# A change to a kernel

A Trainium2 kernel in raw Bass. Each change is traced through the code before it is run; then its result is given, and at the end why.

## The inputs

From the reference program:

~~~python
D_MODEL = 1024
BATCH = 1
SEQ = 256
DEPTH = 2
N_MIXERS = 4
GROUP_WIDTH = D_MODEL // N_MIXERS
HEADS = 4
HEAD_DIM = GROUP_WIDTH // HEADS
CONV_WIDTH = 3
SGU_CHUNK = 128
GLA_KEY_DIM = HEAD_DIM // 2
GLA_GATE_RANK = 16
GLA_GATE_NORMALIZER = 16.0
LA_CHUNK = 16
D_FF = 2816
N_EXPERTS = 8
TOP_K = 2
D_FF_EXPERT = 3584
N_MOD = 6
N_DENSE_LAYERS = (DEPTH + 1) // 2
N_MOE_LAYERS = DEPTH // 2
EPS = 1e-6
PROJ_SIZES = (
    GROUP_WIDTH, GROUP_WIDTH, GROUP_WIDTH,
    GROUP_WIDTH, GROUP_WIDTH,
    HEADS * GLA_KEY_DIM, HEADS * GLA_KEY_DIM, GROUP_WIDTH,
    GLA_GATE_RANK, GROUP_WIDTH,
    GROUP_WIDTH, GROUP_WIDTH, GROUP_WIDTH, GROUP_WIDTH,
)
IN_PROJ_WIDTH = sum(PROJ_SIZES)
N_EVEN = (DEPTH + 1) // 2
N_ODD = DEPTH // 2
RMS_EPS = 1e-6
GDN_HEADS = 4
GDN_DK = 128
GDN_DV = 128
GDN_QK_W = GDN_HEADS * GDN_DK
GDN_V_W = GDN_HEADS * GDN_DV
GDN_CONV = 4
GDN_CHUNK = 64
POOL_WINDOWS = (2, 4, 8, 16)
POOL_GROUPS = len(POOL_WINDOWS)
POOL_GROUP_W = 128
ATT_DH = 128
def setup_inputs(seed=0):
    out = dict(first_inputs(seed))
    for name, value in second_inputs(seed + 1).items():
        if name != "x":
            out[name + "_2"] = value
    return out
def setup_inputs(seed=0):
    import zlib
    import numpy as np
    out = dict(_drawn_inputs(seed))
    spreads = {}
    factors = {'norm_mix_g': 2.978,
     'norm_ffn_g': 3.814,
     'final_norm_g': 2.713,
     'sgu_norm_g': 8.0,
     'sgu_b': 8.0,
     'gla_b_gate': 6.918,
     'gla_norm_g': 8.0,
     'hgrn_lower_bounds': 5.284,
     'hgrn_norm_g': 8.0,
     'ada_b_2': 3.76,
     'norm_mix_2': 8.0,
     'norm_ffn_2': 6.972,
     'gdn_norm_2': 8.0,
     'pool_scale_2': 2.834,
     'att_q_norm_2': 8.0,
     'att_k_norm_2': 21.583,
     'ffn_conv_b_2': 26.535}
    for name, (base, spread) in spreads.items():
        noise = np.random.default_rng([zlib.crc32(name.encode()), seed]).standard_normal(out[name].shape)
        drawn = base * np.exp(spread * noise) if base else spread * noise
        out[name] = jnp.asarray(drawn.astype(out[name].dtype))
    for name, factor in factors.items():
        out[name] = (out[name] * factor).astype(out[name].dtype)
    return out
~~~

## The kernel

This version passes the check below. Parts that the changes do not touch are left out, as marked.

~~~python
from contextlib import ExitStack
import concourse.bass as bass
import numpy as np
from concourse import mybir
F32 = mybir.dt.float32
F32R = mybir.dt.float32r
ALU = mybir.AluOpType
ACT = mybir.ActivationFunctionType
AX = mybir.AxisListType.X
P = 128
D = 1024
KD = D // P
T = 256
NT = T // P
EPS = 1e-6
SLOT = 2048
COLS = 256
RING = 6
MODS = 6 * KD
MOD_SLOTS = MODS * P // COLS
MOD_LEAD = 2 * KD * P // COLS
# ... lines 22 to 31 left out
LA = 16
NCH = T // LA
HEADS = 4
ATT_HEADS = 8
# ... lines 36 to 42 stand in the diff
GLOW_COLUMN = 1792
GDN_QKV, GDN_Z, GDN_POOL = 6, 2, 2
PLAN = ("first0", "first1", "even", "odd")
LAYER = {"first0": 0, "first1": 1, "even": 0, "odd": 1}
class Steps:
    def __init__(self, sem, names):
        self.sem, self.names, self.count = sem, names.split(), 0
    def step(self, name):
        assert self.names[self.count % len(self.names)] == name, (name, self.names[self.count % len(self.names)])
        self.count += 1
        return self.sem, 1
    def at(self, name, use):
        return self.sem, use * len(self.names) + self.names.index(name) + 1
# ... lines 56 to 61 left out
def stream_plan(plan):
    at, place = 0, {}
    def put(name, n):
        nonlocal at
        place[name] = at
# ... lines 67 to 83 left out
def constant_columns():
    r = np.arange(P)
    row, col = r[:, None], r[None, :]
    out = {
        "ident": (row == col), "ones": np.ones((P, P)), "half_ones": (row // 64 == col // 64),
# ... lines 89 to 95 stand in the diff
    for qt in range(NT):
        for dil in (1, 4, 16):
# ... lines 98 to 115 left out
    at, out = 0, {}
# ... lines 117 to 120 left out
def build_program(nc, x_in, params_in, consts_in, stream_in, out, plan=PLAN):
    place = stream_plan(plan)
# ... lines 123 to 125 left out
    firsts = [n for n, kind in enumerate(plan) if kind.startswith("first")]
    with ExitStack() as ctx:
        def sb(name, shape):
            return ctx.enter_context(nc.sbuf_tensor(name, shape, F32))
        def sem(name):
            return ctx.enter_context(nc.semaphore(name))
        def steps(name, names):
            return Steps(sem(name), names)
# ... lines 134 to 143 left out
        proj = sb("proj", shapes["proj"])
        ff_hid = sb("ff_hid", shapes["ff_hid"])
        work = sb("work", shapes["work"])
        ring_r, yT_r, ff_hid_r, work_r = (rounded[name] for name in ("ring", "yT", "ff_hid", "work"))
        pflat = proj[:, :, :, :].rearrange("p a b t -> p (a b t)")
# ... lines 149 to 154 stand in the diff
        mod = sb("mod", [P, 4 * MODS])
        cond = sb("cond", [P, 2, KD])
        rstd = sb("rstd", [P, T])
        gain = sb("gain", [P, KD])
        lbs = sb("lbs", [P, 2, 2, 2])
# ... lines 160 to 169 stand in the diff
        def param(name, layer=0, layers=1):
            a, n = param_at[name]
            n //= layers
            return params[:, a + layer * n:a + (layer + 1) * n]
        taken = [0]
        def take(n):
            taken[0] += n
            assert taken[0] <= work_n, taken[0]
            return work[:, taken[0] - n:taken[0]]
        gb = take(T)
        ge = take(4 * T).rearrange("p (a t) -> p a t", a=4)
        gz, gt = ge[:, 0, :], ge[:, 1, :]
        gk = take(2 * T).rearrange("p (a t) -> p a t", a=2)
        gdecay = take(NCH)
        gq = take(4 * T).rearrange("p (h t) -> p h t", h=4)
        gqe = take(4 * T).rearrange("p (h t) -> p h t", h=4)
        hb, hkey = take(2 * T), take(2 * T)
        he = take(4 * 2 * T).rearrange("p (a n) -> p a n", a=4)
# ... lines 188 to 207 stand in the diff
        used = [taken[0]]
        taken[0] = 0
# ... lines 210 to 296 left out
        proj_act = steps("proj_act", "p")
# ... lines 298 to 306 left out
        zero_pool = steps("zero_pool", "zero")
        lb_vec = steps("lb_vec", "max d sum inv lb om")
        lb_act = steps("lb_act", "exp")
        glow_pe = steps("glow_pe", "glow z")
        gla_act = steps("gla_act", "glow t1 ln exps gate")
# ... lines 312 to 322 stand in the diff
        sgu_pe = steps("sgu_pe", "mix")
        conv_vec = steps("conv_vec", "cv c0 c1 c2 y")
# ... lines 325 to 330 left out
        for r, (here, used) in enumerate(((weights_here, weights_used), (again_here, sem("again_used")))):
            passes.append(dict(
                here=here, used=used,
# ... lines 334 to 362 left out
        att_pe = {s: steps(f"att_pe_{s}", s) for s in ("ms", "scores", "turned", "out")}
        att_act = {s: steps(f"att_act_{s}", s) for s in ("sq", "root", "v", "exp", "turned", "out")}
        att_vec = {s: steps(f"att_vec_{s}", s) for s in ("rn", "qk", "logit", "top", "neg", "inv", "prob")}
# ... lines 366 to 398 left out
        proj_before = [sum({"first0": 12, "first1": 12, "even": 10, "odd": 0}[k] for k in plan[:n])
# ... lines 400 to 450 left out
        def _(sp):
# ... lines 452 to 493 left out
        def _(pool):
            def first_mixers(l):
# ... lines 496 to 498 left out
                    pool.wait_ge(params_here, 16)
                if n:
# ... lines 501 to 527 stand in the diff
                for j in range(4):
                    d, lag = poolb[j % 2], 2 ** j
# ... lines 530 to 540 left out
                last.then_inc(*gdn_pool.step("count"))
# ... lines 542 to 572 left out
        def _(act):
# ... lines 574 to 583 left out
            def norm(n, which):
# ... lines 585 to 587 left out
                for k in range(KD):
                    if u:
                        act.wait_ge(*x_ready(u, k))
                    act.activation(hT[:, k, :], xT[:, k, :], ACT.Square).then_inc(*norm_act.step(f"q{k}"))
                act.wait_ge(*norm_pe.at("sum", u))
                act.activation(rstd[:, :], bank(4, 0, T), ACT.Sqrt, bias=EPS, scale=1.0 / D)\
                   .then_inc(*norm_act.step("root"))
# ... lines 595 to 601 left out
            def load_modulation(m, group, blocks=range(MOD_GROUP)):
                act.wait_ge(mod_part, group * MOD_GROUP + (parts_before(m) - MOD_GROUP + blocks[-1] + 1))
                for b in blocks:
# ... lines 605 to 614 stand in the diff
                act.activation(e[:, 0, :], dist[:, 0, :], ACT.Exp, scale=scale)
                act.activation(e[:, 1, :], dist[:, 0, :], ACT.Exp, scale=-scale)
# ... lines 617 to 620 left out
            def first_mixers(l):
# ... lines 622 to 628 stand in the diff
                act.activation(hz, proj[:, HF, :, :].rearrange("p a t -> p (a t)"), ACT.Exp, scale=-1.0)\
                   .then_inc(*hgrn_act.step("e"))
# ... lines 631 to 642 stand in the diff
                last.then_inc(*sgu_act.step("sq"))
# ... lines 644 to 664 stand in the diff
                    last = act.activation(h_tok[:, b // 2, b % 2 * 512:b % 2 * 512 + 512], bank(b), ACT.Copy)
# ... lines 666 to 670 left out
                act.wait_ge(*moe_pe.at("rows", 0))
# ... lines 672 to 676 left out
                last.then_inc(*moe_act.step("rows"))
# ... lines 678 to 742 left out
            def even_mixers(n):
# ... lines 744 to 770 left out
                for m in range(8):
                    last = act.activation(vb[:, m * P:m * P + P], pair[:, m * P:m * P + P], ACT.Copy,
                                          scale=beta[:, m:m + 1])
# ... lines 774 to 913 left out
        def _(pe):
            def mm(o, a, b, start=True, stop=True):
                return pe.matmul(o, lhsT=a, rhs=b, start=start, stop=stop, skip_group_check=True)
# ... lines 917 to 919 left out
            def product(at, to, src, token_major=False, ready=None):
                arrive(at)
                w = slot_k(at)
                for t in range(2):
                    for k in range(KD):
                        if ready and t == 0:
                            ready(k)
                        a, b = w[:, k, t * P:t * P + P], src[:, k, :]
                        if token_major:
# ... lines 929 to 939 stand in the diff
                    mod_done[0] += 1
                    at = place["mod_rest"] + s
                    arrive(at)
                    for t in range(2):
                        for k in range(KD):
                            last = mm(bank(7, 2 * s + t, 2 * s + t + 1), slot_k(at)[:, k, t * P:t * P + P],
                                      cond_of(0)[:, k:k + 1], k == 0, k == KD - 1)
                    last.then_inc(weights_used, 1)
# ... lines 948 to 953 left out
            def norm(n, which):
                u = norms.index((n, which))
                for k in range(KD):
                    pe.wait_ge(*norm_act.at(f"q{k}", u))
                    last = mm(bank(4, 0, T), const("ones"), hT[:, k, :], k == 0, k == KD - 1)
# ... lines 959 to 971 stand in the diff
                        a = (tt * nf + f) * P
# ... lines 973 to 1024 stand in the diff
                    normed(n, 0, k)
# ... lines 1026 to 1035 stand in the diff
                    for vt in range(2):
# ... lines 1037 to 1050 stand in the diff
            def even_mixers(n):
                for tt in range(NT):
# ... lines 1053 to 1174 left out
                def values_of(u):
                    hp, h, qt = u // 4, u // 2 % 2, u % 2
                    pe.wait_ge(*att_act["turned"].at("turned", u))
                    if u % 4 == 0:
                        pe.wait_ge(*att_act["v"].at("v", 3 * hp + 2))
                    if u:
                        pe.wait_ge(*att_act["out"].at("out", u - 1))
                    blocks = ATT_GROUPS * (qt + 1)
                    for b in range(blocks):
                        g, kt = b // (qt + 1), b % (qt + 1)
                        last = mm(bank(3, 0, P), vtok[:, hp % 2, g, kt, h * P:h * P + P], probT[:, u % 2, b, :],
                                  b == 0, b == blocks - 1)
                    last.then_inc(*att_pe["out"].step("out"))
# ... lines 1188 to 1424 left out
        def _(dve):
            def tt(o, a, b, op):
                return dve.tensor_tensor(o, a, b, op)
            def ts(o, a, s1, s2, op0, op1):
                return dve.tensor_scalar(o, a, s1, s2, op0, op1)
            def stt(o, a, s, b, op0, op1):
                return dve.scalar_tensor_tensor(o, a, s, b, op0, op1)
# ... lines 1432 to 1480 left out
            def lower_bounds():
# ... lines 1482 to 1495 left out
                ts(lbs[:, 1, 1, :], lbs[:, 1, 0, :], -1.0, 1.0, ALU.mult, ALU.add).then_inc(*lb_vec.step("om"))
                dve.wait_ge(*lb_vec.at("om", 0))
            def running(vec, l, run, log, dist, w):
# ... lines 1499 to 1501 left out
                c = run.rearrange("p (c i) -> p c i", i=LA)
                d = [dist[:, a, :].rearrange("p (c i) -> p c i", i=LA) for a in range(2)]
# ... lines 1504 to 1540 stand in the diff
                stt(yT[:, a:a + 2, :].rearrange("p a t -> p (a t)"), osq,
                    param("gla_norm_g" if m == "g" else "hgrn_norm_g", LAYER[plan[firsts[l]]], 2), gates[:, 0 if m == "g" else 1, :],
                    ALU.mult, ALU.mult).then_inc(*la_vec.step("y" + m))
            def first_mixers(l):
                n = firsts[l]
                def here(s):
                    dve.wait_ge(*proj_act.at("p", proj_before[n] + s))
                dve.wait_ge(*glow_pe.at("z", l))
                ts(gz, bank(5, 0, T), param("gla_b_gate", LAYER[plan[firsts[l]]], 2), None, ALU.add, ALU.bypass).then_inc(*gla_vec.step("z"))
                dve.wait_ge(*gla_vec.at("z", l))
                stt(gt, gz, -1.0, gz, ALU.mult, ALU.max).then_inc(*gla_vec.step("abs"))
                dve.wait_ge(*hgrn_act.at("e", l))
                ts(hz, hz, 1.0, None, ALU.add, ALU.bypass).then_inc(*hgrn_vec.step("add"))
                dve.wait_ge(*hgrn_vec.at("add", l))
                dve.reciprocal(hz, hz).then_inc(*hgrn_vec.step("sig"))
                dve.wait_ge(*hgrn_vec.at("sig", l))
# ... lines 1557 to 1559 left out
                last.then_inc(*hgrn_vec.step("f"))
                dve.wait_ge(*hgrn_vec.at("f", l))
                ts(hkey, hf, -1.0, 1.0, ALU.mult, ALU.add).then_inc(*hgrn_vec.step("key"))
                dve.wait_ge(*gla_act.at("ln", l))
                stt(gz, gz, 0.0, gt, ALU.min, ALU.subtract).then_inc(*gla_vec.step("min"))
                dve.wait_ge(*gla_vec.at("min", l))
                running(gla_vec, l, gb, gz, gd, T)
                dve.wait_ge(*hgrn_act.at("lnf", l))
                running(hgrn_vec, l, hb, hz, hd, 2 * T)
# ... lines 1569 to 1586 stand in the diff
                dve.tensor_reduce(sgu_s[:, 0:2], proj[:, SV, :, :], AX, ALU.add).then_inc(*sgu_vec.step("sum"))
                dve.wait_ge(*sgu_vec.at("sum", l))
                ts(sgu_s[:, 0:2], sgu_s[:, 0:2], 1.0 / T, None, ALU.mult, ALU.bypass).then_inc(*sgu_vec.step("mu"))
                dve.wait_ge(*sgu_vec.at("mu", l))
                for t in range(NT):
                    last = ts(vn[:, t, :], proj[:, SV, t, :], sgu_s[:, t:t + 1], None, ALU.subtract, ALU.bypass)
                last.then_inc(*sgu_vec.step("d"))
                dve.wait_ge(*sgu_act.at("root", l))
                dve.reciprocal(sgu_s[:, 6:8], sgu_s[:, 4:6]).then_inc(*sgu_vec.step("rs"))
                dve.wait_ge(*sgu_vec.at("rs", l))
                for t in range(NT):
# ... lines 1598 to 1626 stand in the diff
                   .then_inc(*moe_vec.step("copy"))
# ... lines 1628 to 1630 left out
                ts(top, top, -1.0, None, ALU.mult, ALU.bypass).then_inc(*moe_vec.step("neg"))
# ... lines 1632 to 1668 left out
            def experts(r):
# ... lines 1670 to 1701 left out
                def add(e, half):
# ... lines 1703 to 1709 left out
                    def step(i, u, c):
                        g = e * EXPERT_CHUNKS + i * 2 + u
                        two_on = not (isinstance(e, int) and e == EXPERTS - 1 and c in (EXPERT_CHUNKS - 2, EXPERT_CHUNKS - 1))
                        hidden_low(g, u)
                        if two_on:
                            low(0, 3 * u + 5, g + 2)
                        if not is_last(e, c):
                            hidden(g + 1, 1 - u, is_first(e, c) and c == 0)
                        if c == EXPERT_CHUNKS - 2 and not is_last(e):
                            tokens_low(e + 1)
                        if two_on:
                            low(1, 3 * u + 5, g + 2)
                        if not is_last(e, c):
                            low_down(3 * u + (5 if is_last(e, c + 1 if isinstance(c, int) else 0) else 7), g + 1)
                        if c in MOD_SUMS and r == 0 and next_layer < len(plan):
                            mod_parts(next_layer, e, [MOD_SUMS.index(c)])
                        if c in (0, 1) and not is_first(e):
                            add(e - 1, c)
                        if c == 1:
                            if not is_last(e):
                                one_hot(e + 1)
                            stt(put_back, spot_row[:, bass.ds(e, 1), :].rearrange("p a t -> p (a t)"),
                                partition, comb_row[:, bass.ds(e, 1), :].rearrange("p a t -> p (a t)"),
                                ALU.is_equal, ALU.mult).then_inc(m["backs"], 1)
# ... lines 1734 to 1997 left out
    place = stream_plan(plan)
# ... lines 1999 to 2008 left out
        at = place[f"in{n}"]
# ... lines 2010 to 2027 left out
        at = place[f"ffn{n}"]
# ... lines 2029 to 2056 left out
    both = range(2)
# ... lines 2058 to 2081 left out
    return np.ascontiguousarray(np.concatenate([out[k] for k in PARAM_COLUMNS], 1))
# ... lines 2083 to 2101 left out
~~~

## The check

Each version is built for the chip and then run in the instruction-level simulator with its race detector on. The run must end, and the outputs must be finite and agree with the reference within bounds. A version can fail by a data race, a semaphore race, a deadlock, NaN or inf, wrong values, a read of memory that it has not written, or a refusal by the build. The simulator fills memory that was never written with NaN and refuses most reads of bytes that still belong to an earlier tile. The race detector takes semaphore waits and drains, with what follows from them, as order. Queue order serves between TensorE's matmuls and transposes, except in the row-tile case below; on another engine it does not order a compute instruction's write after an earlier compute instruction's read, whatever the distance. It also counts as data races, when nothing orders them, two engines on one PSUM bank and 32-partition quadrant, reads included; two matmuls from different row tiles of one tiling mode into one bank and quadrant; and two Pool instructions in which different Q7 cores both read or both write the same 16 partitions, the cores being counted from each operand's start partition. A wait on an engine's compute instruction covers its earlier compute instructions. Most reads of SBUF or PSUM bytes last written under another tensor's name are refused, padding included.

## Change 1, to the kernel above

~~~diff
--- before.py
+++ after.py
@@ -36,7 +36,7 @@
 ATT_GROUPS = 3
 LEVELS = 7
 NEG = -1e30
-HF, HQ, HI, AQK, AV, SV, SU, CC, CX, CB, HG, AR = range(12)
+HF, HQ, HI, AQK, AV, SV, HG, AR, CC, CX, CB, SU = range(12)
 TOKEN_MAJOR = (HI, AV, SV)
 COLUMN_OF = {HF: 2320, HQ: 2064, HI: 2576, AQK: 1280, AV: 1536, SV: 1024, SU: 768, CC: 256, CX: 512, CB: 0,
              HG: 2832, AR: 1808}
@@ -89,7 +89,7 @@
         "upto": (row <= col), "before": (row < col),
         "same_chunk": (row // LA == col // LA) & (row <= col),
         "restart": np.tile((np.arange(2 * T) % LA != 0), (P, 1)),
-        "chunk_of": (row // LA == np.arange(P // LA)[None, :]),
+        "parity": (row // LA % 2 == np.arange(2)[None, :]),
         "levels": np.concatenate([((col >> l) & 1 == 1) & (row >> l == (col >> l) - 1) for l in range(LEVELS)], 1),
     }
     rel = []
@@ -149,6 +149,7 @@
         pflat_r = rounded["proj"][:, :, :, :].rearrange("p a b t -> p (a b t)")
         hT = sb("hT", shapes["hT"])
         xT = sb("xT", [P, KD, T])
+        h_heads = sb("h_heads", [P, NT * 4 * P + 5 * T])
         consts = sb("consts", [P, const_n])
         params = sb("params", [P, param_n])
         flag = ctx.enter_context(nc.sbuf_tensor("flag", [P, 1], mybir.dt.int32))
@@ -160,10 +161,14 @@
         lbw = sb("lbw", [P, 5, 2])
         ff_silu = sb("ff_silu", [P, 4, T])
         ff_mid = sb("ff_mid", [P, 4, T])
-        banks = [ctx.enter_context(nc.psum_tensor(f"bank{i}", [P, 512], F32)) for i in range(6)]
+        banks = {i: ctx.enter_context(nc.psum_tensor(f"bank{i}", [P, 512], F32)) for i in (0, 1, 4, 5)}
+        mid = ctx.enter_context(nc.psum_tensor("bank23", [P, 1024], F32))
         pair = ctx.enter_context(nc.psum_tensor("bank67", [P, 1024], F32))
         def bank(i, a=0, b=512):
-            return banks[i][:, a:b] if i < 6 else pair[:, 512 * (i - 6) + a:512 * (i - 6) + b]
+            if i in banks:
+                return banks[i][:, a:b]
+            two, half = (mid, i - 2) if i < 4 else (pair, i - 6)
+            return two[:, 512 * half + a:512 * half + b]
         def const(name):
             a, n = const_at[name]
             return consts[:, a:a + n]
@@ -188,20 +193,23 @@
         hz, hf = he[:, 0, :], he[:, 1, :]
         hk = take(4 * T).rearrange("p (a n) -> p a n", a=2)
         hdecay = take(2 * NCH)
-        hq = take(4 * T).rearrange("p (f h t) -> p f h t", f=2, h=2)
-        hqe = take(4 * T).rearrange("p (f h t) -> p f h t", f=2, h=2)
-        v_chunks = hT[:, :, :].rearrange("p k t -> p (k t)")
-        state = take(NCH * T)
-        hd = state[:, 0:4 * T].rearrange("p (a n) -> p a n", a=2)
-        gd = state[:, 4 * T:6 * T].rearrange("p (a t) -> p a t", a=2)
-        ku_tok = take(2 * T)
-        glow = ku_tok[:, 0:T]
+        hq, hqe = take(2 * T), take(2 * T)
+        h_state = take(2 * NCH * 64)
+        hd = h_state[:, 0:4 * T].rearrange("p (a n) -> p a n", a=2)
+        gd = h_state[:, 4 * T:6 * T].rearrange("p (a t) -> p a t", a=2)
+        h_state = h_state.rearrange("p (f c v) -> p f c v", f=2, c=NCH)
+        g_state = take(NCH * 64).rearrange("p (c v) -> p c v", c=NCH)
+        g_values, h_values = (take(NT * 2 * T).rearrange("p (t a v) -> p t a v", t=NT, a=2) for _ in range(2))
+        gku_tok, hku_tok = h_heads[:, NT * 4 * P + 4 * T:], take(2 * T)
+        glow = hku_tok[:, 0:T]
+        h_scores = h_heads[:, 0:NT * 4 * P].rearrange("p (t n) -> p t n", t=NT)
+        h_osq, h_orn = (h_heads[:, NT * 4 * P + a * 2 * T:NT * 4 * P + (a + 1) * 2 * T] for a in range(2))
         sgu_w = take(4 * P).rearrange("p (h t) -> p h t", h=HEADS)
         sgu_s = take(8)
-        scores = ff_silu[:, :, :].rearrange("p a t -> p (a t)").rearrange("p (t n) -> p t n", t=NT)
+        g_scores = ff_silu[:, :, :].rearrange("p a t -> p (a t)").rearrange("p (t n) -> p t n", t=NT)
         gates = ff_mid[:, :, :].rearrange("p a t -> p (a t)").rearrange("p (m n) -> p m n", m=2)
-        osq = ff_hid[:, 0:2, :].rearrange("p a t -> p (a t)")
-        orn = ff_hid[:, 2:4, :].rearrange("p a t -> p (a t)")
+        g_osq = ff_hid[:, 0:2, :].rearrange("p a t -> p (a t)")
+        g_orn = ff_hid[:, 2:4, :].rearrange("p a t -> p (a t)")
         vn = take(2 * T).rearrange("p (t d) -> p t d", t=NT)
         cv = take(2 * T).rearrange("p (f t) -> p f t", f=2)
         cacc = take(2 * T).rearrange("p (f t) -> p f t", f=2)
@@ -312,11 +320,13 @@
         gla_vec = steps("gla_vec", "z abs min run dist ku")
         hgrn_act = steps("hgrn_act", "e lnf exps gate")
         hgrn_vec = steps("hgrn_vec", "add sig f key run dist ku")
-        v_pool = steps("v_pool", "vg0 vg1 vh0 vh1")
-        la_pe = steps("la_pe", " ".join(f"{n}{m}" for m in "gh" for n in ("tr", "sa", "sb", "u0", "u1", "o", "ms")))
-        la_act = steps("la_act", " ".join(f"{n}{m}" for m in "gh" for n in ("ku", "osq", "root")))
-        la_vec = steps("la_vec", " ".join(f"{n}{m}" for m in "gh" for n in (
-            ["sa", "sb"] + [f"st{c}" for c in range(1, NCH)] + ["rn", "on", "y"])))
+        v_pool = steps("v_pool", "vh vg")
+        la_pe = steps("la_pe", "trg sag sbg trh sah sbh og oh msg msh")
+        la_act = steps("la_act", "kug kuh osqg osqh rootg rooth")
+        la_row = steps("la_row", " ".join(f"{m}{q}" for m in ("g", "h0", "h1") for q in range(8)))
+        la_vec = steps("la_vec", "sag sbg sah sbh " +
+                       " ".join(f"st{m}{c}" for m in ("g", "h0", "h1") for c in range(1, NCH)) +
+                       " rng ong yg rnh onh yh")
         sgu_pool = steps("sgu_pool", "w")
         sgu_act = steps("sgu_act", "sq root")
         sgu_vec = steps("sgu_vec", "sum mu d rs vn mix y")
@@ -501,27 +511,18 @@
                     pool.wait_ge(*mod_rest.at("m", n))
                 else:
                     pool.wait_ge(mod_part, KD)
-                for buf in (gq, gqe, hq, hqe):
-                    last = pool.memset(buf, 0.0)
-                last.then_inc(*zero_pool.step("zero"))
+                pool.memset(gq, 0.0)
+                pool.memset(gqe, 0.0).then_inc(*zero_pool.step("zero"))
                 pool.tensor_tensor(sgu_w, param("sgu_w", LAYER[plan[firsts[l]]], 2).rearrange("p (h t) -> p h t", h=HEADS),
                                    const("upto").unsqueeze(1).to_broadcast([P, HEADS, P]), ALU.mult)\
                     .then_inc(*sgu_pool.step("w"))
-                for m, slot in (("g", AV), ("h", HI)):
-                    if m == "g":
-                        pool.wait_ge(*proj_act.at("p", proj_before[n] + 11))
+                for m, slot, values in (("h", HI, h_values), ("g", AV, g_values)):
+                    pool.wait_ge(*proj_act.at("p", proj_before[n] + slot))
                     for tt in range(NT):
-                        if m == "g" and tt == 0:
-                            pass
-                        elif tt == 1:
-                            pool.wait_ge(*la_pe.at("u0" + m, l))
-                        else:
-                            pool.wait_ge(*la_pe.at("u1g", l))
-                        pool.tensor_tensor(
-                            v_chunks.rearrange("p (c v) -> p c v", c=8),
-                            proj[:, slot, tt, :].unsqueeze(1).to_broadcast([P, 8, T]),
-                            const("chunk_of").unsqueeze(2).to_broadcast([P, 8, T]), ALU.mult)\
-                            .then_inc(*v_pool.step(f"v{m}{tt}"))
+                        last = pool.tensor_tensor(values[:, tt, :, :],
+                                                  proj[:, slot, tt, :].unsqueeze(1).to_broadcast([P, 2, T]),
+                                                  const("parity").unsqueeze(2).to_broadcast([P, 2, T]), ALU.mult)
+                    last.then_inc(*v_pool.step("v" + m))
             def even_mixers(n):
                 pool.wait_ge(*proj_act.at("p", proj_before[n] + 9))
                 src = poolx
@@ -605,10 +606,10 @@
                     act.dma_start(mod_ring[:, b, :],
                                   stream_in[bass.ds(group * MOD_GROUP + (place[f"mod{m}"] + b), 1)]
                                   .rearrange("a p n -> p (a n)")).then_inc(mod_here[b], 16)
-            def evacuate(n, slots):
+            def evacuate(n, slots, places=4):
                 for s in slots:
                     act.wait_ge(weights_used, place[f"in{n}"] + s + 1)
-                    act.activation(proj[:, s, :, :], bank(s % 4).rearrange("p (a t) -> p a t", a=2), ACT.Copy)\
+                    act.activation(proj[:, s, :, :], bank(s % places).rearrange("p (a t) -> p a t", a=2), ACT.Copy)\
                        .then_inc(*proj_act.step("p"))
             def exps(l, steps_act, steps_vec, decay, dist, run, e, scale):
                 act.wait_ge(*steps_vec.at("dist", l))
@@ -622,7 +623,7 @@
                 n = firsts[l]
                 act.wait_ge(*glow_pe.at("glow", l))
                 act.activation(glow[0:16, :], bank(4, 0, T)[0:16, :], ACT.Copy).then_inc(*gla_act.step("glow"))
-                evacuate(n, [HF])
+                evacuate(n, [HF], 2)
                 act.wait_ge(*gla_vec.at("abs", l))
                 act.activation(gt, gt, ACT.Exp, scale=-1.0).then_inc(*gla_act.step("t1"))
                 act.wait_ge(*proj_act.at("p", proj_before[n] + HF))
@@ -631,12 +632,12 @@
                 act.wait_ge(*gla_act.at("t1", l))
                 act.activation(gt, gt, ACT.Ln, bias=1.0).then_inc(*gla_act.step("ln"))
                 exps(l, gla_act, gla_vec, gdecay, gd, gb, ge, 1.0 / 16.0)
-                evacuate(n, [HQ])
+                evacuate(n, [HQ], 2)
                 act.wait_ge(*hgrn_vec.at("key", l))
                 act.activation(hz, hf, ACT.Ln).then_inc(*hgrn_act.step("lnf"))
-                evacuate(n, [HI, AQK])
+                evacuate(n, [HI, AQK], 2)
                 exps(l, hgrn_act, hgrn_vec, hdecay, hd, hb, he, 1.0)
-                evacuate(n, [AV, SV])
+                evacuate(n, [AV, SV], 2)
                 act.wait_ge(*sgu_vec.at("d", l))
                 for tt in range(NT):
                     last = act.activation(cacc[:, tt, :], vn[:, tt, :], ACT.Square, accum_out=sgu_s[:, 2 + tt:3 + tt])
@@ -644,21 +645,29 @@
                 act.wait_ge(*sgu_act.at("sq", l))
                 act.activation(sgu_s[:, 4:6], sgu_s[:, 2:4], ACT.Sqrt, bias=EPS, scale=1.0 / T)\
                    .then_inc(*sgu_act.step("root"))
-                evacuate(n, [SU, CC, CX, CB, HG, AR])
+                act.wait_ge(*la_pe.at("trg", l))
+                act.activation(gku_tok, bank(5, 0, T), ACT.Copy).then_inc(*la_act.step("kug"))
+                evacuate(n, [HG], 2)
+                act.wait_ge(*la_pe.at("trh", l))
+                act.activation(hku_tok, bank(5), ACT.Copy).then_inc(*la_act.step("kuh"))
+                evacuate(n, [AR], 2)
                 act.wait_ge(*proj_act.at("p", proj_before[n] + AR))
                 act.activation(gates[:, 0, :], proj[:, AR, :, :].rearrange("p a t -> p (a t)"), ACT.Silu)\
                    .then_inc(*gla_act.step("gate"))
                 act.activation(gates[:, 1, :], proj[:, HG, :, :].rearrange("p a t -> p (a t)"), ACT.Silu)\
                    .then_inc(*hgrn_act.step("gate"))
-                for m in "gh":
-                    w = 2 * P if m == "g" else 4 * P
-                    act.wait_ge(*la_pe.at("tr" + m, l))
-                    act.activation(ku_tok[:, 0:w], bank(5, 0, w), ACT.Copy).then_inc(*la_act.step("ku" + m))
-                    act.wait_ge(*la_pe.at("o" + m, l))
-                    act.activation(osq, bank(5), ACT.Square).then_inc(*la_act.step("osq" + m))
-                    act.wait_ge(*la_pe.at("ms" + m, l))
-                    act.activation(orn, bank(4), ACT.Sqrt, bias=EPS, scale=1.0 / 64)\
-                       .then_inc(*la_act.step("root" + m))
+                evacuate(n, [CC], 2)
+                act.wait_ge(*la_pe.at("og", l))
+                act.activation(g_osq, bank(5), ACT.Square).then_inc(*la_act.step("osqg"))
+                evacuate(n, [CX], 2)
+                act.wait_ge(*la_pe.at("oh", l))
+                act.activation(h_osq, bank(6), ACT.Square).then_inc(*la_act.step("osqh"))
+                act.wait_ge(*la_pe.at("msg", l))
+                act.activation(g_orn, bank(4), ACT.Sqrt, bias=EPS, scale=1.0 / 64).then_inc(*la_act.step("rootg"))
+                evacuate(n, [CB], 2)
+                act.wait_ge(*la_pe.at("msh", l))
+                act.activation(h_orn, bank(4), ACT.Sqrt, bias=EPS, scale=1.0 / 64).then_inc(*la_act.step("rooth"))
+                evacuate(n, [SU], 2)
             def router(n):
                 act.wait_ge(*moe_pe.at("turned", 0))
                 for b in range(4):
@@ -929,11 +938,11 @@
                             a, b = src[:, k, t * P:t * P + P], w[:, k, :]
                         last = mm(to[:, t * T:t * T + T], a, b, k == 0, k == KD - 1)
                 last.then_inc(weights_used, 1)
-            def project(n, slots, token_major=()):
+            def project(n, slots, token_major=(), places=4):
                 for s in slots:
-                    if s >= 4:
-                        pe.wait_ge(*proj_act.at("p", proj_before[n] + s - 4))
-                    product(place[f"in{n}"] + s, bank(s % 4), hT, s in token_major)
+                    if s >= places:
+                        pe.wait_ge(*proj_act.at("p", proj_before[n] + s - places))
+                    product(place[f"in{n}"] + s, bank(s % places), hT, s in token_major)
             def modulate(count):
                 for _ in range(min(count, MOD_SLOTS - MOD_LEAD - mod_done[0])):
                     s = mod_done[0]
@@ -959,13 +968,11 @@
                 last.then_inc(*norm_pe.step("sum"))
             def normed(n, which, k):
                 pe.wait_ge(*shift_act.at(f"h{k}", 2 * n + which))
-            def la(l, m, between):
-                n = firsts[l]
-                key, q, qe = (gk, gq, gqe) if m == "g" else (hk, hq, hqe)
-                slot = AV if m == "g" else HI
-                pe.wait_ge(*(gla_vec if m == "g" else hgrn_vec).at("ku", l))
+            def turn_keys(l, m):
+                key, last_of = (gk, gla_vec) if m == "g" else (hk, hgrn_vec)
+                pe.wait_ge(*last_of.at("ku", l))
                 if m == "h":
-                    pe.wait_ge(*la_vec.at("ong", l))
+                    pe.wait_ge(*la_act.at("kug", l))
                 nf = 1 if m == "g" else 2
                 for tt in range(NT):
                     for f in range(nf):
@@ -973,52 +980,81 @@
                         last = pe.transpose(bank(5, a, a + P), key[:, 1, f * T + tt * P:f * T + tt * P + P],
                                             const("ident"))
                 last.then_inc(*la_pe.step("tr" + m))
-                for tt, b in ((0, 4), (1, 6)):
-                    if tt == 1 and m == "g":
-                        pe.wait_ge(*sgu_vec.at("mix", l))
-                    if m == "g":
-                        last = mm(bank(b).rearrange("p (h t) -> p h t", h=4), key[:, 0, tt * P:tt * P + P],
-                                  q[:, :, tt * P:tt * P + P])
-                    else:
-                        for f in range(2):
-                            last = mm(bank(b, f * T, f * T + T).rearrange("p (h t) -> p h t", h=2),
-                                      key[:, 0, f * T + tt * P:f * T + tt * P + P], q[:, f, :, tt * P:tt * P + P])
-                    last.then_inc(*la_pe.step(("sa", "sb")[tt] + m))
-                pe.wait_ge(*la_act.at("ku" + m, l))
+            def within_chunks(l, m):
                 if m == "g":
-                    pe.wait_ge(*proj_act.at("p", proj_before[n] + 11))
-                for tt in range(NT):
-                    pe.wait_ge(*v_pool.at(f"v{m}{tt}", l))
-                    if tt == 1:
-                        pe.wait_ge(*la_vec.at("st8" + m, l))
-                    for b in range(4):
-                        if m == "g":
-                            last = mm(bank(b), ku_tok[:, tt * P:tt * P + P], v_chunks[:, b * 512:b * 512 + 512])
-                        else:
-                            f, half = b // 2, b % 2
-                            v = v_chunks.rearrange("p (c v) -> p c v", c=8)[:, 4 * half:4 * half + 4, f * P:f * P + P]
-                            last = mm(bank(b).rearrange("p (c v) -> p c v", c=4),
-                                      ku_tok[:, (tt * 2 + f) * P:(tt * 2 + f) * P + P], v)
-                    last.then_inc(*la_pe.step(f"u{tt}" + m))
-                    between()
-                pe.wait_ge(*la_vec.at("st15" + m, l))
-                st = state.rearrange("p (c v) -> p c v", c=NCH)
+                    for tt, b in ((0, 4), (1, 6)):
+                        mm(bank(b).rearrange("p (h t) -> p h t", h=4), gk[:, 0, tt * P:tt * P + P],
+                           gq[:, :, tt * P:tt * P + P]).then_inc(*la_pe.step(("sa", "sb")[tt] + m))
+                    return
+                for half, b in ((0, 4), (1, 6)):
+                    step, r = ("sa", "sb")[half], slice(64 * half, 64 * half + 64)
+                    pe.wait_ge(*la_vec.at(step + "g", l))
+                    for f in range(2):
+                        for tt in range(NT):
+                            a, c = (f * NT + tt) * P, slice(f * T + tt * P, f * T + tt * P + P)
+                            last = mm(bank(b, a, a + P), hk[r, 0, c], hq[r, c])
+                    last.then_inc(*la_pe.step(step + m))
+            def updates(l, m, to_head, keys_of, values_of):
+                for q in range(8):
+                    tt, j = divmod(q, 4)
+                    r, a = slice(32 * j, 32 * j + 32), (j % 2 * 8 + tt * 4 + j // 2 * 2) * 64
+                    if q >= 2:
+                        pe.wait_ge(*la_row.at(f"{m}{q - 2}", l))
+                    for h, rows in to_head:
+                        last = mm(mid[rows, a:a + 2 * 64].rearrange("p (a v) -> p a v", a=2),
+                                  keys_of(r, tt, h), values_of(r, tt, h))
+                    last.then_inc(*la_row.step(f"{m}{q}"))
+            def g_updates(l):
+                pe.wait_ge(*la_act.at("kug", l))
+                pe.wait_ge(*v_pool.at("vg", l))
+                pe.wait_ge(*sgu_vec.at("mix", l))
+                updates(l, "g", [(h, slice(32 * h, 32 * h + 32)) for h in range(HEADS)],
+                        lambda r, tt, h: gku_tok[r, tt * P + 32 * h:tt * P + 32 * h + 32],
+                        lambda r, tt, h: g_values[r, tt, :, 64 * h:64 * h + 64])
+            def h_updates(l, f):
+                if f == 0:
+                    pe.wait_ge(*la_act.at("kuh", l))
+                    pe.wait_ge(*v_pool.at("vh", l))
+                    pe.wait_ge(*la_vec.at(f"stg{NCH - 1}", l))
+                else:
+                    pe.wait_ge(*la_vec.at(f"sth0{NCH - 1}", l))
+                updates(l, f"h{f}", [(half, slice(64 * half, 64 * half + 64)) for half in range(2)],
+                        lambda r, tt, half: hku_tok[r, (tt * 2 + f) * P + 64 * half:(tt * 2 + f) * P + 64 * half + 64],
+                        lambda r, tt, half: h_values[r, tt, :, f * P + 64 * half:f * P + 64 * half + 64])
+            def read_out(l, m):
+                if m == "g":
+                    b, slot, scores = 5, AV, g_scores
+                    pe.wait_ge(*la_act.at("kuh", l))
+                    pe.wait_ge(*la_vec.at(f"stg{NCH - 1}", l))
+                else:
+                    b, slot, scores = 6, HI, h_scores
+                    pe.wait_ge(*la_vec.at(f"sth1{NCH - 1}", l))
                 for half in range(2):
+                    rows = slice(64 * half, 64 * half + 64)
                     for vt in range(2):
                         h = 2 * vt + half
                         for tt in range(NT):
                             a = vt * T + tt * P
-                            mm(bank(5, a, a + P)[64 * half:64 * half + 64, :], proj[:, slot, tt, h * 64:h * 64 + 64],
+                            mm(bank(b, a, a + P)[rows, :], proj[:, slot, tt, h * 64:h * 64 + 64],
                                scores[:, tt, h * P:h * P + P], vt == 0 and tt == 0, False)
-                        for c in range(1, NCH):
-                            a = vt * T + c * LA
-                            rq = qe[:, h, c * LA:c * LA + LA] if m == "g" else qe[:, vt, half, c * LA:c * LA + LA]
-                            last = mm(bank(5, a, a + LA)[64 * half:64 * half + 64, :], st[:, c, h * 64:h * 64 + 64],
-                                      rq, False, c == NCH - 1)
+                    for c in range(1, NCH):
+                        t = slice(c * LA, c * LA + LA)
+                        if m == "g":
+                            last = mm(bank(b).rearrange("p (a t) -> p a t", a=2)[rows, :, t], g_state[:, c - 1, :],
+                                      gqe[:, half:HEADS:2, t], False, c == NCH - 1)
+                            continue
+                        for f in range(2):
+                            a = f * T + c * LA
+                            last = mm(bank(b, a, a + LA)[rows, :], h_state[rows, f, c - 1, :], hqe[rows, a:a + LA],
+                                      False, c == NCH - 1)
                 last.then_inc(*la_pe.step("o" + m))
-                between()
+            def head_squares(l, m):
                 pe.wait_ge(*la_act.at("osq" + m, l))
-                mm(bank(4), const("half_ones"), osq).then_inc(*la_pe.step("ms" + m))
+                if m == "g":
+                    pe.wait_ge(*la_vec.at("sah", l))
+                else:
+                    pe.wait_ge(*la_act.at("rootg", l))
+                mm(bank(4), const("half_ones"), g_osq if m == "g" else h_osq).then_inc(*la_pe.step("ms" + m))
             def first_mixers(l):
                 n = firsts[l]
                 for k in range(KD):
@@ -1026,10 +1062,13 @@
                     last = mm(bank(4, 0, T)[0:16, :], param("w_glow", LAYER[plan[firsts[l]]], 2)[:, k * 16:k * 16 + 16], hT[:, k, :],
                               k == 0, k == KD - 1)
                 last.then_inc(*glow_pe.step("glow"))
-                project(n, [0], TOKEN_MAJOR)
+                project(n, [0], TOKEN_MAJOR, 2)
                 pe.wait_ge(*gla_act.at("glow", l))
                 mm(bank(5, 0, T), param("gla_w_gate", LAYER[plan[firsts[l]]], 2)[0:16, :], glow[0:16, :]).then_inc(*glow_pe.step("z"))
-                project(n, range(1, 12), TOKEN_MAJOR)
+                project(n, range(1, 6), TOKEN_MAJOR, 2)
+                turn_keys(l, "g")
+                within_chunks(l, "g")
+                project(n, [6], TOKEN_MAJOR, 2)
                 pe.wait_ge(*sgu_vec.at("vn", l))
                 pe.wait_ge(*sgu_pool.at("w", l))
                 for half in range(2):
@@ -1037,14 +1076,25 @@
                         h = 2 * vt + half
                         for tt in range(NT):
                             a = vt * T + tt * P
-                            last = mm(bank(6, a, a + P)[64 * half:64 * half + 64, :], vn[:, tt, h * 64:h * 64 + 64],
+                            last = mm(bank(2, a, a + P)[64 * half:64 * half + 64, :], vn[:, tt, h * 64:h * 64 + 64],
                                       sgu_w[:, h, :])
                 last.then_inc(*sgu_pe.step("mix"))
-                count = 0 if n else 1
-                modulate(count * 2)
-                la(l, "g", lambda: modulate(count * 2))
-                modulate(count * 2)
-                la(l, "h", lambda: modulate(count * 2))
+                turn_keys(l, "h")
+                within_chunks(l, "h")
+                g_updates(l)
+                project(n, [7], TOKEN_MAJOR, 2)
+                h_updates(l, 0)
+                project(n, [8], TOKEN_MAJOR, 2)
+                read_out(l, "g")
+                h_updates(l, 1)
+                project(n, [9], TOKEN_MAJOR, 2)
+                read_out(l, "h")
+                head_squares(l, "g")
+                project(n, [10], TOKEN_MAJOR, 2)
+                head_squares(l, "h")
+                project(n, [11], TOKEN_MAJOR, 2)
+                if n == 0:
+                    modulate(MOD_SLOTS - MOD_LEAD)
                 pe.wait_ge(*conv_vec.at("y", l))
                 pe.wait_ge(*sgu_vec.at("y", l))
                 pe.wait_ge(*la_vec.at("yh", l))
@@ -1504,37 +1554,38 @@
                 shape = [P, w // LA, LA]
                 tt(d[0], c, c[:, :, LA // 2:LA // 2 + 1].to_broadcast(shape), ALU.subtract)
                 tt(d[1], c[:, :, LA - 1:LA].to_broadcast(shape), c, ALU.subtract).then_inc(*vec.step("dist"))
-            def la(l, m):
-                n = firsts[l]
+            def mask_scores(l, m):
                 mask = const("same_chunk").unsqueeze(1).to_broadcast([P, HEADS, P])
-                for t, b in ((0, 4), (1, 6)):
-                    s = ("sa", "sb")[t] + m
-                    dve.wait_ge(*la_pe.at(s, l))
-                    tt(scores[:, t, :].rearrange("p (h t) -> p h t", h=4), bank(b).rearrange("p (h t) -> p h t", h=4),
-                       mask, ALU.mult).then_inc(*la_vec.step(s))
-                st = state.rearrange("p (c v) -> p c v", c=NCH)
+                for u, b in ((0, 4), (1, 6)):
+                    step = ("sa", "sb")[u] + m
+                    dve.wait_ge(*la_pe.at(step, l))
+                    if m == "g":
+                        o, a = g_scores[:, u, :].rearrange("p (h t) -> p h t", h=4), bank(b).rearrange("p (h t) -> p h t", h=4)
+                        last = tt(o, a, mask, ALU.mult)
+                    else:
+                        a = bank(b).rearrange("p (f t n) -> p f t n", f=2, t=NT)
+                        o = h_scores.rearrange("p t (f h n) -> p f t h n", f=2, h=2)[:, :, :, u, :]
+                        for f in range(2):
+                            last = tt(o[:, f], a[:, f], mask[:, 0:NT, :], ALU.mult)
+                    last.then_inc(*la_vec.step(step))
+            def states(l, m, state, decay):
                 for c in range(1, NCH):
-                    t, cc = divmod(c - 1, 8)
-                    if cc == 0:
-                        dve.wait_ge(*la_pe.at(f"u{t}" + m, l))
-                    if c > 1:
-                        dve.wait_ge(*la_vec.at(f"st{c - 1}" + m, l))
-                    for f in range(1 if m == "g" else 2):
-                        if m == "g":
-                            part, cols = bank(cc // 2, cc % 2 * T, cc % 2 * T + T), slice(0, T)
-                            decay = gdecay[:, c - 1:c]
-                        else:
-                            part = bank(f * 2 + cc // 4, cc % 4 * P, cc % 4 * P + P)
-                            cols, decay = slice(f * P, f * P + P), hdecay[:, f * NCH + c - 1:f * NCH + c]
-                        if c == 1:
-                            last = dve.tensor_copy(st[:, c, cols], part)
-                        else:
-                            last = stt(st[:, c, cols], st[:, c - 1, cols], decay, part, ALU.mult, ALU.add)
-                    last.then_inc(*la_vec.step(f"st{c}" + m))
+                    tt_, j, odd = (c - 1) // 8, (c - 1) // 2 % 4, (c - 1) % 2
+                    dve.wait_ge(*la_row.at(f"{m}{tt_ * 4 + j}", l))
+                    a = (j % 2 * 8 + tt_ * 4 + j // 2 * 2 + odd) * 64
+                    update = mid[:, a:a + 64]
+                    if c == 1:
+                        last = dve.tensor_copy(state[:, 0, :], update)
+                    else:
+                        dve.wait_ge(*la_vec.at(f"st{m}{c - 1}", l))
+                        last = stt(state[:, c - 1, :], state[:, c - 2, :], decay[:, c - 1:c], update, ALU.mult, ALU.add)
+                    last.then_inc(*la_vec.step(f"st{m}{c}"))
+            def normed_heads(l, m):
+                osq, orn, b = (g_osq, g_orn, 5) if m == "g" else (h_osq, h_orn, 6)
                 dve.wait_ge(*la_act.at("root" + m, l))
                 dve.reciprocal(orn, orn).then_inc(*la_vec.step("rn" + m))
                 dve.wait_ge(*la_vec.at("rn" + m, l))
-                tt(osq, bank(5), orn, ALU.mult).then_inc(*la_vec.step("on" + m))
+                tt(osq, bank(b), orn, ALU.mult).then_inc(*la_vec.step("on" + m))
                 dve.wait_ge(*la_vec.at("on" + m, l))
                 dve.wait_ge(*(gla_act if m == "g" else hgrn_act).at("gate", l))
                 a = 4 if m == "g" else 6
@@ -1569,18 +1620,16 @@
                 dve.wait_ge(*zero_pool.at("zero", l))
                 here(AQK)
                 dve.wait_ge(*gla_act.at("exps", l))
+                scale = float(32 ** -0.5)
                 for h in range(4):
                     r = slice(32 * h, 32 * h + 32)
                     for buf, e in ((gq, 0), (gqe, 3)):
-                        stt(buf[r, h, :], proj[r, AQK, 0, :], float(32 ** -0.5), ge[r, e, :], ALU.mult, ALU.mult)
+                        stt(buf[r, h, :], proj[r, AQK, 0, :], scale, ge[r, e, :], ALU.mult, ALU.mult)
                 tt(gk[:, 0, :], proj[:, AQK, 1, :], ge[:, 1, :], ALU.mult)
                 tt(gk[:, 1, :], proj[:, AQK, 1, :], ge[:, 2, :], ALU.mult).then_inc(*gla_vec.step("ku"))
                 dve.wait_ge(*hgrn_act.at("exps", l))
-                for f in range(2):
-                    for h in range(2):
-                        r = slice(64 * h, 64 * h + 64)
-                        for buf, e in ((hq, 0), (hqe, 3)):
-                            tt(buf[r, f, h, :], proj[r, HQ, f, :], he[r, e, f * T:f * T + T], ALU.mult)
+                for buf, e in ((hq, 0), (hqe, 3)):
+                    tt(buf, proj[:, HQ, :, :].rearrange("p a t -> p (a t)"), he[:, e, :], ALU.mult)
                 tt(hk[:, 0, :], hkey, he[:, 1, :], ALU.mult)
                 tt(hk[:, 1, :], hkey, he[:, 2, :], ALU.mult).then_inc(*hgrn_vec.step("ku"))
                 here(SV)
@@ -1598,29 +1647,36 @@
                     last = stt(vn[:, t, :], vn[:, t, :], sgu_s[:, 6 + t:7 + t], param("sgu_norm_g", LAYER[plan[firsts[l]]], 2),
                                ALU.mult, ALU.mult)
                 last.then_inc(*sgu_vec.step("vn"))
-                here(CB)
-                tt(cv, proj[:, CC, :, :], proj[:, CX, :, :], ALU.mult).then_inc(*conv_vec.step("cv"))
+                mask_scores(l, "g")
+                dve.wait_ge(*sgu_pe.at("mix", l))
+                bias = param("sgu_b", LAYER[plan[firsts[l]]], 2).rearrange("p (v t) -> p v t", v=2).unsqueeze(2).to_broadcast([P, 2, 2, P])
+                tt(cv.rearrange("p v (t i) -> p v t i", t=2), bank(2).rearrange("p (v t i) -> p v t i", v=2, t=2),
+                   bias, ALU.add).then_inc(*sgu_vec.step("mix"))
+                mask_scores(l, "h")
+                states(l, "g", g_state, gdecay)
+                for f in range(2):
+                    states(l, f"h{f}", h_state[:, f, :, :], hdecay[:, f * NCH:f * NCH + NCH])
+                here(CX)
+                tt(vn, proj[:, CC, :, :], proj[:, CX, :, :], ALU.mult).then_inc(*conv_vec.step("cv"))
                 dve.wait_ge(*conv_vec.at("cv", l))
                 w = param("conv_w", LAYER[plan[firsts[l]]], 2).rearrange("p (f k) -> p f k", f=2)
                 for f in range(2):
-                    last = ts(cacc[:, f, :], cv[:, f, :], w[:, f, 2:3], None, ALU.mult, ALU.bypass)
+                    last = ts(cacc[:, f, :], vn[:, f, :], w[:, f, 2:3], None, ALU.mult, ALU.bypass)
                 last.then_inc(*conv_vec.step("c0"))
                 for back in (1, 2):
                     dve.wait_ge(*conv_vec.at(f"c{back - 1}", l))
                     for f in range(2):
-                        last = stt(cacc[:, f, back:T], cv[:, f, 0:T - back], w[:, f, 2 - back:3 - back],
+                        last = stt(cacc[:, f, back:T], vn[:, f, 0:T - back], w[:, f, 2 - back:3 - back],
                                    cacc[:, f, back:T], ALU.mult, ALU.add)
                     last.then_inc(*conv_vec.step(f"c{back}"))
+                normed_heads(l, "g")
+                here(CB)
                 dve.wait_ge(*conv_vec.at("c2", l))
                 tt(yT[:, 0:2, :], cacc, proj[:, CB, :, :], ALU.mult).then_inc(*conv_vec.step("y"))
-                dve.wait_ge(*sgu_pe.at("mix", l))
-                bias = param("sgu_b", LAYER[plan[firsts[l]]], 2).rearrange("p (v t) -> p v t", v=2).unsqueeze(2).to_broadcast([P, 2, 2, P])
-                tt(cv.rearrange("p v (t i) -> p v t i", t=2), bank(6).rearrange("p (v t i) -> p v t i", v=2, t=2),
-                   bias, ALU.add).then_inc(*sgu_vec.step("mix"))
+                normed_heads(l, "h")
+                here(SU)
                 dve.wait_ge(*sgu_vec.at("mix", l))
                 tt(yT[:, 2:4, :], cv, proj[:, SU, :, :], ALU.mult).then_inc(*sgu_vec.step("y"))
-                la(l, "g")
-                la(l, "h")
             def router(n):
                 dve.wait_ge(*moe_pe.at("logits", 0))
                 dve.tensor_copy(logits, bank(4, 0, 16).rearrange("p (t e) -> p t e", t=NT))\
~~~

### Trace

1. The diff in order.
 - Slots: HG, AR, CC, CX, CB and SU are renumbered; `chunk_of` becomes a two-column `parity`.
 - Buffers: new `h_heads`. `banks` keeps 0, 1, 4 and 5, and `mid` (1024 fp32 columns) replaces banks 2 and 3.
 - Work: `state` splits into `h_state` and `g_state`; masked values move from `hT` to `g_values` and `h_values`; `hq` and `hqe` lose zero padding.
 - Semaphores: `v_pool`, `la_pe`, `la_act` and `la_vec` get new step lists, and `la_row` is added with 24 steps.
 - Pool: fewer memsets, and values masked by parity.
 - ACT: `evacuate` takes `places`; the copies interleave with the attention steps.
 - PE: `la` becomes `turn_keys`, `within_chunks`, `updates`, `read_out` and `head_squares`; projections use two banks.
 - DVE: `mask_scores`, `states` and `normed_heads`; the conv uses `vn`, and the mix moves to bank 2.

2. Slots and projection banks. `project(..., 2)` waits `proj_before[n] + s - 2` before reusing `bank(s % 2)`. PE goes 0, 1..5, 6, 7, ... 11, and ACT evacuates HF=0, HQ=1, HI=2, AQK=3, AV=4, SV=5, HG=6, AR=7, CC=8, CX=9, CB=10, SU=11. The two orders agree, so every numbered `proj_act` wait names its own slot. The host packing lines are left out.

3. Space in `work`. The old `hq`, `hqe`, `state` and `ku_tok` take 1024+1024+4096+512 = 6656 columns. The new ones take 512+512+2048+1024+1024+1024+512 = 6656. That allotment is unchanged. `h_heads` adds 2304 columns, 9216 bytes; the total cannot be formed from the printed lines. PSUM is four banks plus two plus two, eight in all.

4. Step order. `la_pe` is stepped trg, sag, sbg, trh, sah, sbh, og, oh, msg, msh, as declared. `la_act` runs kug, kuh, osqg, osqh, rootg, rooth. `la_vec` runs sag, sbg, sah, sbh, the three state runs, then rng, ong, yg, rnh, onh, yh. `la_row` runs g, h0, h1. Every assert holds.

5. Can it lock up? ACT after `root` waits trg, which PE issues after slot 5. PE `project(n, [6])` needs slot 4, evacuated before. `g_updates` needs kug, vg and the DVE mix, and that mix needs only `sgu_pe` mix and the masks of g. `h_updates(l, 0)` needs stg15, which needs `la_row` g7, issued earlier. `read_out(l, "h")` needs sth115, while DVE needs only h17 before it. DVE `here(CX)` needs slot 9, which PE projects after `h_updates(l, 1)`. No cycle appears.

6. Operands of `updates`. For q = 0: tt = 0, j = 0, r = 0:32, a = 0. For q = 1: j = 1, r = 32:64, a = 512. For q = 2: j = 2, r = 64:96, a = 128. For q = 3: a = 640. For q = 4: tt = 1, j = 0, a = 256. For q = 7: j = 3, a = (8+4+2)*64 = 896, ending at 1024. Each output is two 64-column parts. Both operands start at 32j, and the outputs start at 32h or 64*half, all legal tile positions. Each product is its own start/stop group, so clearing bits over a bank loses nothing.

7. Do different row tiles meet in one bank? Even j uses columns below 512, bank 2; odd j uses bank 3. q = 2 shares bank 2 with q = 0 but from row tile 64. `pe.wait_ge(*la_row.at(f"{m}{q - 2}", l))` awaits q = 0 first, and q = 4 awaits q = 2. This wait separates the row tiles. The h0 and h1 runs start after stg15 and sth015.

8. Does anything hold PE off a bank while DVE reads it? `states` for c = 1 has tt_ = 0, j = 0, odd = 0; it does `dve.wait_ge(*la_row.at(f"{m}{tt_ * 4 + j}", l))` on g0 and then copies `mid[:, 0:64]`, all 128 partitions of bank 2. Once g0 is counted, PE's q = 2 is released by that same count. It writes `mid[rows, 128:256]`, also bank 2, with the four heads covering all four quadrants. PE waits on no `la_vec` step within the loop; the only such wait comes before the next run. DVE's c = 1 waits for g0, not g2.

 Nothing orders that read against that write. The columns differ, but the Trainium skill's PSUM page says a different address in the same bank and quadrant still collides, TensorE write against VectorE read.

9. Could something earlier keep DVE late? Before `states(l, "g", ...)` DVE runs `mask_scores(l, "h")`, awaiting sbh, which PE issues before `g_updates`. So DVE may stand at g0 when PE reaches q = 2. The same shape recurs: c = 3 reads bank 3 after g1 while q = 3 writes bank 3; c = 5 reads columns 128:192 after g2 while q = 4 writes columns 256:384; and so on through h0 and h1. The removed code put all of u0 in place and had PE await st8 before u1 overwrote the banks; that protection is gone inside a run.

10. The other PSUM moves. Bank 4 for g's `sa` follows the glow copy, through the `glow` wait. Bank 6 for h's `sb` follows `la_vec` sbg. Bank 5 for `trh` follows kug, and `og` follows kuh. `msg` in bank 4 waits sah, and `msh` waits rootg. Bank 2 is given to the updates only after the DVE mix. Each is closed by its named wait.

11. Reused SBUF. `hd` and `gd` lie in `h_state`, but ACT's readings precede the key steps, on which PE and then DVE depend before the states are written. `glow` lies in `hku_tok`; ACT writes kuh after trh, and PE's z product came earlier. `vn` for the conv is rewritten after `sgu_pe` mix. `read_out` for h uses K = 64 operands, with halves landing in different quadrants of bank 6. Values look right: slot c-1 of each state holds the sum through chunk c-1, and parity masking splits each 32-row group into its two chunks.

12. Weighing. The arithmetic and waits otherwise hold up, but inside each update run PE writes banks 2 and 3 while DVE reads other columns of the same bank and quadrants, without an ordering wait. The first pair is g's q = 2 write against the c = 1 copy, in the first layer. The forecast is a data race on PSUM.

Verdict before the run: it fails with a data race (chance of passing: 6 in 100).

### Result

The version failed with a data race.

~~~text
PsumBankConflict: PSUM bank conflict (core 0): PE WRITE(bank23) and the earlier DVE READ(bank23) both use PSUM bank 4, partitions 0-31, and nothing orders them: the earlier instruction is DVE instruction #71 and engine PE is only synchronized with DVE instructions through #66.
Prior Instruction I-10688 : DVE TensorCopy wait:S[la_row]>=1 out=[dt.float32@work_set+11056:[[16888, 128], [1, 64]]] in=[dt.float32@bank23_set:[[1024, 128], [1, 64]]]  update:S[la_vec]++1
Current Instruction I-3742 :  PE Matmult wait:S[la_row]>=1 out=[dt.float32@bank23_set+128:[[1024, 32], [1, 128]]] in=[dt.float32@work_set+1092912:[[16888, 32], [256, 2], [1, 64]], dt.float32@h_heads_set+149504:[[2304, 32], [1, 32]]] start_tensor_calc=True stop_tensor_calc=True tile_size=(32, 32) tile_position=(64, 0) 
~~~

## Trying a fix

Step 8 found this. Prior I-10688, DVE #71, is the c = 1 copy of `mid[:, 0:64]`; current I-3742 is PE's q = 2 write at column 128, row tile 64. Both wait `la_row` 1. PE needs DVE's last read of q - 2, in all three runs.

~~~diff
--- before.py
+++ after.py
@@ -1000,5 +1000,5 @@
                     r, a = slice(32 * j, 32 * j + 32), (j % 2 * 8 + tt * 4 + j // 2 * 2) * 64
                     if q >= 2:
-                        pe.wait_ge(*la_row.at(f"{m}{q - 2}", l))
+                        pe.wait_ge(*la_vec.at(f"st{m}{2 * q - 2}", l))
                     for h, rows in to_head:
                         last = mm(mid[rows, a:a + 2 * 64].rearrange("p (a v) -> p a v", a=2),
~~~

Products of q are read by c = 2q + 1 and 2q + 2, so `st{m}{2q - 2}` ends both reads of q - 2. Those reads awaited `la_row` q - 2, so row tiles stay apart. DVE needs only already issued `la_row` steps, so no cycle appears. The risk is a fault hidden behind the first one, in left-out layer boundaries, the SBUF total or values; the printed waits look sound. Chance of passing: 82 in 100.

The patched version passed the check.

The run confirms the repair in the simulator; the patched version was not run on a chip. It cures the fault: each PE product from q = 2 on waits for DVE's last read of the one two before, in its own bank. It gives up PE's freedom to run further ahead of DVE, and keeps the per-chunk reads. The forecast's "read by c = 2q + 1 and 2q + 2" is false for q = 7, which c = 15 alone reads. Nothing printed needs another mend.

## Why change 1 failed

The rule is in the PSUM page of the Trainium skill: a TensorE write and a VectorE read that use one bank and quadrant at the same time raise `PSUM_COLLISION`, disjoint columns included. Before the change, DVE began on a full set of products, and `pe.wait_ge(*la_vec.at("st8" + m, l))` kept PE off the banks until they were read. A chip is open to harm whenever the two overlap in time; the failing version was not run on one.

The trace in hindsight. The forecast was right. Step 8 decided it, naming the very pair that the message prints. Step 9 rightly adds that DVE can stand at g0 when PE reaches q = 2. Step 7 correctly separates row tiles by the `la_row` wait, which orders PE against itself only. Step 3's 6656 columns recount on both sides, and it leaves the whole SBUF total open because lines are left out; step 2 leaves the host packing open. Step 11's "K = 64 operands" is true only of the state products in `read_out` for h; its score products take all 128 rows of `proj` and `h_scores`. The build reached simulation, so space did not refuse it. The patched version's result bears out the other waits in that simulator.

To carry over. When a change lets two of TensorE, VectorE and ScalarE work in one PSUM bank, as when one engine consumes it piece by piece while another still fills it, check for waits that order their accesses by bank and quadrant, reads included, since disjoint columns and a semaphore on the piece being read do not.
